# A change to a kernel

A Trainium2 kernel in raw Bass. Each change is traced through the code before it is run; then its result is given, and at the end why.

## The inputs

From the reference program:

~~~python
D_MODEL = 1024
BATCH = 1
SEQ = 512
DEPTH = 1
HEAD_DIM = 64
MOBA_HEADS = 8
MOBA_BLOCK = 256
MOBA_TOPK = 3
SWA_Q_HEADS = 8
SWA_KV_HEADS = 2
SWA_WINDOW = 128
N_REL_BUCKETS = 32
REL_MAX_DISTANCE = 2048
D_FF = 4 * D_MODEL
Q_CHUNK = 128
NORM_EPS = 1e-6
MOBA_WIDTH = MOBA_HEADS * HEAD_DIM
SWA_Q_WIDTH = SWA_Q_HEADS * HEAD_DIM
SWA_KV_WIDTH = SWA_KV_HEADS * HEAD_DIM
N_ATTN_HEADS = MOBA_HEADS + SWA_Q_HEADS
IN_WIDTH = 3 * MOBA_WIDTH + SWA_Q_WIDTH + 2 * SWA_KV_WIDTH + 2 * D_MODEL
kernel_name = "hybrid_moba_swa_gated_block"
_drawn_inputs = setup_inputs
def setup_inputs(seed: int = 0) -> dict:
    key = jax.random.key(seed)
    ks = jax.random.split(key, 20)
    f32 = jnp.float32
    nrm = lambda k, shape, s: jax.random.normal(k, shape, f32) * s
    return {
        "x": nrm(ks[0], (BATCH, SEQ, D_MODEL), 1.0),
        "rel_bias": nrm(ks[1], (N_REL_BUCKETS, N_ATTN_HEADS), 0.5),
        "g_mix": 1.0 + nrm(ks[2], (DEPTH, D_MODEL), 0.02),
        "w_in": nrm(ks[3], (DEPTH, D_MODEL, IN_WIDTH), D_MODEL ** -0.5),
        "b_gate": nrm(ks[4], (DEPTH, 2 * D_MODEL), 0.02),
        "q_norm_a": 1.0 + nrm(ks[5], (DEPTH, HEAD_DIM), 0.02),
        "k_norm_a": 1.0 + nrm(ks[6], (DEPTH, HEAD_DIM), 0.02),
        "q_norm_b": 1.0 + nrm(ks[7], (DEPTH, HEAD_DIM), 0.02),
        "k_norm_b": 1.0 + nrm(ks[8], (DEPTH, HEAD_DIM), 0.02),
        "sinks": nrm(ks[9], (DEPTH, SWA_Q_HEADS), 0.5),
        "w_branch_a": nrm(ks[10], (DEPTH, MOBA_WIDTH, D_MODEL), MOBA_WIDTH ** -0.5),
        "w_branch_b": nrm(ks[11], (DEPTH, SWA_Q_WIDTH, D_MODEL), SWA_Q_WIDTH ** -0.5),
        "w_out": nrm(ks[12], (DEPTH, D_MODEL, D_MODEL), D_MODEL ** -0.5),
        "g_ffn": 1.0 + nrm(ks[13], (DEPTH, D_MODEL), 0.02),
        "w_ff1": nrm(ks[14], (DEPTH, D_MODEL, D_FF), D_MODEL ** -0.5),
        "w_ff2": nrm(ks[15], (DEPTH, D_FF, D_MODEL), D_FF ** -0.5),
    }
def setup_inputs(seed=0):
    import zlib
    import numpy as np
    out = dict(_drawn_inputs(seed))
    spreads = {}
    factors = {'g_mix': 8.0,
     'b_gate': 8.0,
     'q_norm_a': 8.0,
     'k_norm_a': 8.0,
     'q_norm_b': 8.0,
     'k_norm_b': 8.0,
     'sinks': 29.841,
     'g_ffn': 8.669}
    for name, (base, spread) in spreads.items():
        noise = np.random.default_rng([zlib.crc32(name.encode()), seed]).standard_normal(out[name].shape)
        drawn = base * np.exp(spread * noise) if base else spread * noise
        out[name] = __import__('jax').numpy.asarray(drawn.astype(out[name].dtype))
    for name, factor in factors.items():
        out[name] = (out[name] * factor).astype(out[name].dtype)
    return out
~~~

## The kernel

This version passes the check below. Parts that the changes do not touch are left out, as marked.

~~~python
import numpy as np
import concourse.bass as bass
from concourse import mybir
from contextlib import ExitStack
D, S, HD, DFF = 1024, 512, 64, 4096
P = 128
KT = D // P
QT = S // P
NBUCKET, MAXDIST, WINDOW = 32, 2048, 128
EPS = 1e-6
MASK = -1e30
NH = 16
KV_B, V_B = 0, 5
N_QKV, N_GATE, N_BRANCH, N_OUT = 18, 16, 8, 8
G_GATE = N_QKV
G_BRANCH = G_GATE + N_GATE
G_OUT = G_BRANCH + N_BRANCH
G_FF = G_OUT + N_OUT
CHUNKS = 4
PER_CHUNK = 16
N_SLABS = G_FF + CHUNKS * PER_CHUNK
LATE = G_BRANCH + 2
LOOP_FROM = LATE + 2
RAW, WS = 4, 2
FIRST = 2
N_REST = KT // FIRST - 1
WARM_UP = 10
QKV_KIND = ["k", "q", "q", "q", "q", "v"] + ["k", "q"] * 4 + ["v"] * 4
QKV_TILE = [0, 1, 2, 3, 4, 0] + [5, 9, 6, 10, 7, 11, 8, 12] + [1, 2, 3, 4]
K_SLAB = {t: g for g, t in enumerate(QKV_TILE) if QKV_KIND[g] == "k"}
Y_B, Y_A = 1, 9
C_MIX, C_FFN, C_BGATE, C_NORM, C_SINK, N_PAR = 0, 8, 16, 32, 36, 44
T_A, T_B, N_TAB = 0, 640, 1024
STEPS = 4 * NH // 2
def norm_column(slab):
    return C_NORM + (0 if slab < V_B else 2) + (QKV_KIND[slab] == "q")
def build(nc, x_t, slabs, params, table, onehot, tab_dram, out):
    F32, R = mybir.dt.float32, mybir.dt.float32r
    ALU, ACT = mybir.AluOpType, mybir.ActivationFunctionType
    ctx = ExitStack()
    with ctx:
        def sb(name, shape, dt):
            return ctx.enter_context(nc.sbuf_tensor(name, shape, dt))
        def sem(name):
            return ctx.enter_context(nc.semaphore(name))
        w_raw = sb("w_raw", [P, RAW, D], F32)
        w_hi, w_lo = sb("w_hi", [P, WS, D], R), sb("w_lo", [P, WS, D], R)
        x_hi, x_lo = sb("x_hi", [P, KT, S], R), sb("x_lo", [P, KT, S], R)
        qk_hi, qk_lo = sb("qk_hi", [P, 13, S], R), sb("qk_lo", [P, 13, S], R)
        v_parts = sb("v_parts", [P, 5, QT, 4, HD], R)
# ... lines 51 to 62 left out
        bank = [ctx.enter_context(nc.psum_tensor(f"bank{i}", [P, 512], F32)) for i in range(8)]
# ... lines 64 to 74 left out
        tmp_a, tmp_b = probs[:, 0, :], probs[:, 1, :]
        arrived = [sem(f"slab_arrived{i}") for i in range(RAW)]
        x_arrived = [sem(f"x_arrived{i}") for i in range(KT)]
        par_arrived = sem("par_arrived")
        tab_arrived = sem("tab_arrived")
# ... lines 80 to 84 left out
        w_hi_ready, w_lo_ready = sem("w_hi_ready"), sem("w_lo_ready")
        slab_done = sem("slab_done")
        acc_read = sem("acc_read")
        x_hi_ready, x_lo_ready = sem("x_hi_ready"), sem("x_lo_ready")
        xsq_ready, xsum_ready = sem("xsq_ready"), sem("xsum_ready")
        first_arrived = [sem("first_arrived0"), sem("first_arrived1")]
        first_ready = sem("first_ready")
        rest_ready = sem("rest_ready")
# ... lines 93 to 108 left out
        m_hi_ready, m_lo_ready = sem("m_hi_ready"), sem("m_lo_ready")
        x2_arrived = [sem(f"x2_arrived{i}") for i in range(KT)]
        x1_hi_ready, x1_lo_ready = sem("x1_hi_ready"), sem("x1_lo_ready")
        x1sq_ready, x1sum_ready = sem("x1sq_ready"), sem("x1sum_ready")
# ... lines 113 to 117 left out
        def qk_count(slab):
            return sum(kind != "v" for kind in QKV_KIND[:slab])
        def v_count(slab):
            return sum(kind == "v" for kind in QKV_KIND[:slab])
        def read(g):
            return g - N_QKV + 1
        def acc(g):
            return bank[{3: 5, 4: 6, 5: 7}.get(g, g % 3)]
        N_QK, N_V = qk_count(N_QKV), v_count(N_QKV)
        def key_tiles(i, qt):
            return QT - 1 - qt, min(2, qt + 1) if i < 8 else qt + 1
        HEADS = [slice(0, HD), slice(HD, P)]
        def units(step):
            p, qt = step // QT, QT - 1 - step % QT
            return [(2 * step + e, 2 * p + e, e, qt) for e in range(2)]
        def slot(u):
            return (u % 4) ^ 2
        def reversed_tiles(i, qt):
            k0, nk = key_tiles(i, qt)
            return slice(P * k0, P * (k0 + nk))
        def q_tile(i):
            return (1 + i // 2) if i < 8 else (Y_A + i // 2 - 4)
        def k_tile(i):
            return 0 if i < 8 else 5 + i // 2 - 4
        def y_tile(p):
            return (Y_B + p) if p < 4 else (Y_A + p - 4)
        def branch_banks(n):
            return (bank[3], bank[1]) if n % 2 else (bank[0], bank[4])
        def y_bank(e):
            return bank[2] if e else bank[7]
        def y_part(i):
            return store[0:HD, 14 + i % 2, :] if i < NH - 4 else bias_m[0:HD, i % 2, :]
        HALF_TOKENS = [slice(0, S // 2), slice(S // 2, S)]
        block = ctx.enter_context(nc.Block())
        @block.sync
        def _(sp):
            def load_slab(g):
                if g >= RAW:
                    if g < RAW + 2:
                        sp.wait_ge(first_ready, g - RAW + 1)
                    if g > RAW:
                        sp.wait_ge(w_lo_ready, g - RAW)
                    else:
                        sp.wait_ge(rest_ready, N_REST)
                sp.dma_start(w_raw[:, g % RAW, :], slabs[g]).then_inc(arrived[g % RAW], 16)
            def load_first(g):
                sp.dma_start(w_raw[:, g, 0:FIRST * P], slabs[g][:, 0:FIRST * P]).then_inc(first_arrived[g], 16)
            def load_rest(g):
                sp.dma_start(w_raw[:, g, FIRST * P:D], slabs[g][:, FIRST * P:D]).then_inc(arrived[g], 16)
            def load_bias(i):
                if i >= 4:
                    sp.wait_ge(max_ready, 8 * (i // 2 - 1))
                else:
                    sp.wait_ge(tab_stored, 16)
                at, n = (T_B, 2 * P) if i < 8 else (T_A, S)
                src = bass.AP(tensor=tab_dram.tensor, offset=i * N_TAB + at, ap=[[1, P], [1, n]])
                sp.dma_start(bias_m[:, i % 4, 0:n], src).then_inc(bias_arrived[i % 4], 16)
            sp.dma_start(par[:, :], params).then_inc(par_arrived, 16)
            for k in range(KT):
                sp.dma_start(store[:, k, :], x_t[k]).then_inc(x_arrived[k], 16)
                if k == 0:
                    load_first(0)
                if k == 1:
                    load_rest(0)
            load_first(1)
            load_rest(1)
            sp.dma_start(hot, onehot).then_inc(tab_arrived, 16)
            sp.dma_start(tabw[0:NBUCKET, :], table).then_inc(tab_arrived, 16)
            for g in range(2, G_FF):
                if g == 14:
                    sp.wait_ge(tab_copied, 2)
                    sp.dma_start(tab_dram, tab).then_inc(tab_stored, 16)
                if g == 16:
                    for i in range(4):
                        load_bias(i)
                if g >= G_GATE + 7 and (g - G_GATE - 3) % 2 == 0 and g - G_GATE - 3 < NH:
                    load_bias(g - G_GATE - 3)
                    load_bias(g - G_GATE - 2)
                if G_BRANCH + 6 <= g < G_OUT + 6:
                    n = g - G_BRANCH - 6
                    sp.wait_ge(acc_read, read(G_BRANCH + n))
                    sp.dma_start(store[:, n, :], x_t[n]).then_inc(x2_arrived[n], 16)
                load_slab(g)
            with sp.Fori(0, CHUNKS) as c:
                for k in range(PER_CHUNK):
                    g = sp.snap(c * PER_CHUNK + (G_FF + k))
                    sp.wait_ge(w_lo_ready, c * PER_CHUNK + (G_FF + k - RAW))
                    sp.dma_start(w_raw[:, (G_FF + k) % RAW, :],
                                 slabs[bass.ds(g, 1)].rearrange("a p n -> (a p) n")
                                 ).then_inc(arrived[(G_FF + k) % RAW], 16)
            for n in range(KT - 1):
                sp.wait_ge(out_ready, n + 1)
                sp.dma_start(out[n], store[:, 8 + n, :]).then_inc(out_stored, 16)
            for h, part in enumerate(HALF_TOKENS):
                sp.wait_ge(out_ready, KT + h)
                sp.dma_start(out[KT - 1][:, part], store[:, 8 + KT - 1, part]).then_inc(out_stored, 16)
            sp.wait_ge(out_stored, 16 * (KT + 1))
        @block.gpsimd
        def _(pool):
            pool.memset(ident[:, :], 0.0).then_inc(ident_ready, 1)
            pool.wait_ge(ident_ready, 1)
            pool.affine_select(out=ident[:, :], in_=ident[:, :], compare_op=ALU.not_equal, fill=1.0,
                               base=0, pattern=[[-1, P]], channel_multiplier=1).then_inc(ident_ready, 1)
            def split_lo(g, count):
                pool.wait_ge(w_hi_ready, count)
                pool.tensor_tensor(w_lo[:, g % WS, :], w_raw[:, g % RAW, :],
                                   w_hi[:, g % WS, :].bitcast(F32), ALU.subtract).then_inc(w_lo_ready, 1)
            for g in range(2):
                pool.wait_ge(w_hi_ready, 2 * g + 2)
                for k in range(FIRST, KT, FIRST):
                    part = slice(P * k, P * (k + FIRST))
                    pool.tensor_tensor(w_lo[:, g, part], w_raw[:, g, part], w_hi[:, g, part].bitcast(F32),
                                       ALU.subtract).then_inc(w_lo_ready if g and k + FIRST == KT else rest_ready, 1)
            def qk_split_lo(g):
                t, n = QKV_TILE[g], qk_count(g)
                pool.wait_ge(qk_hi_ready, n + 1)
                pool.tensor_tensor(qk_lo[:, t, :], pre[n % 2], qk_hi[:, t, :].bitcast(F32),
                                   ALU.subtract).then_inc(qk_lo_ready, 1)
            def normalise(step):
                for u, i, e, qt in units(step):
                    n = P * key_tiles(i, qt)[1]
                    pool.wait_ge(rec_ready, step + 1)
                    pool.tensor_scalar(probs[:, u % 4, 0:n], probs[:, u % 4, 0:n], rec[:, u % 8:u % 8 + 1], 1.0,
                                       ALU.mult, ALU.mult).then_inc(probs_ready, 1)
            def y_lo(p):
                pool.wait_ge(y_hi_ready, p + 1)
                pool.tensor_tensor(qk_lo[:, y_tile(p), :], y_both[:, :], qk_hi[:, y_tile(p), :].bitcast(F32),
                                   ALU.subtract).then_inc(y_lo_ready, 1)
            for s in range(2, G_GATE + 2):
                split_lo(s, s + 3)
                g = s - 4 if s <= V_B + 3 else s - 3
                if 0 <= g < N_QKV and QKV_KIND[g] != "v":
                    qk_split_lo(g)
            for step in range(STEPS + 1):
                if step >= 1:
                    normalise(step - 1)
                if step >= 3 and step % 2:
                    s = G_GATE + 2 + (step - 3) // 2
                    split_lo(s, s + 3)
                if step >= 8 and step % 4 == 0:
                    y_lo(step // 4 - 2)
            split_lo(G_BRANCH + 1, G_BRANCH + 4)
            split_lo(LATE + 1, LATE + 4)
            with pool.Fori(0, (N_SLABS - LOOP_FROM) // RAW) as c:
                for k in range(RAW):
                    split_lo(LOOP_FROM + k, c * RAW + (LOOP_FROM + k + 3))
        @block.scalar
        def _(act):
            def split_hi(g, c=None):
                at = 0 if c is None else c * PER_CHUNK
                act.wait_ge(arrived[g % RAW], 16 * (g // RAW + 1) + (0 if c is None else c * (16 * PER_CHUNK // RAW)))
                if g >= WS:
                    act.wait_ge(slab_done, at + (g - WS + 1))
                act.activation(w_hi[:, g % WS, :], w_raw[:, g % RAW, :], ACT.Copy).then_inc(w_hi_ready, 1)
            def hi_part(g, part, loaded):
                act.wait_ge(loaded, 16)
                act.activation(w_hi[:, g, part], w_raw[:, g, part], ACT.Copy).then_inc(w_hi_ready, 1)
            act.preload_act_table_set("natural_log_exp_and_others")
            act.wait_ge(par_arrived, 16)
            for k in range(KT):
                if k == 1:
                    hi_part(0, slice(0, FIRST * P), first_arrived[0])
                if k == 2:
                    hi_part(0, slice(FIRST * P, D), arrived[0])
                act.wait_ge(x_arrived[k], 16)
                act.activation(x_hi[:, k, :], store[:, k, :], ACT.Copy,
                               scale=par[:, C_MIX + k:C_MIX + k + 1]).then_inc(x_hi_ready, 1)
            hi_part(1, slice(0, FIRST * P), first_arrived[1])
            hi_part(1, slice(FIRST * P, D), arrived[1])
            for k in range(KT):
                if k == 3:
                    split_hi(2)
                if k > 4:
                    act.wait_ge(xsum_ready, k - 4)
                act.activation(xsq[k % 4] if k else x_sum, store[:, k, :], ACT.Square).then_inc(xsq_ready, 1)
            def qkv_square(g):
                if QKV_KIND[g] != "v":
                    n = qk_count(g)
                    act.wait_ge(slab_done, g + 1)
                    if n:
                        act.wait_ge(sq_lo_ready, n)
                        act.wait_ge(ss_done, n)
                    act.activation(sq_hi, acc(g)[:, :], ACT.Square).then_inc(sq_ready, 1)
                    act.activation(sq, acc(g)[:, :], ACT.Square).then_inc(sq_ready, 1)
            def power(out_, square, in_, ready, count):
                act.activation(out_, in_, ACT.Ln).then_inc(ready, 1)
                act.wait_ge(ready, count - 2)
                act.activation(out_, out_, ACT.Exp, scale=-0.5).then_inc(ready, 1)
                act.wait_ge(ready, count - 1)
                act.activation(square, out_, ACT.Square).then_inc(ready, 1)
            def qkv_hi(g):
                t = QKV_TILE[g]
                if QKV_KIND[g] != "v":
                    act.wait_ge(pre_ready, qk_count(g) + 1)
                    n = qk_count(g) % 2
                    act.activation(qk_hi[:, t, :], pre[n], ACT.Copy).then_inc(qk_hi_ready, 1)
                else:
                    act.wait_ge(vt_done, v_count(g) + 1)
                    act.activation(v_parts[:, t, :, 0::2, :],
                                   bank[5][:, :].rearrange("p (t e d) -> p t e d", t=QT, e=2),
                                   ACT.Copy).then_inc(v_hi_ready, 1)
            def qkv_root(g):
                if QKV_KIND[g] != "v":
                    n = qk_count(g)
                    act.wait_ge(ss_read, n + 1)
                    if n:
                        act.wait_ge(fix_ready, 2 * n)
                    power(root, root_sq, mean_sq, root_ready, 3 * n + 3)
            for g in range(N_QKV):
                if g and QKV_KIND[g - 1] == "v":
                    qkv_hi(g - 1)
                if g == 1:
                    split_hi(3)
                if g == 2:
                    qkv_square(3)
                elif g not in (3, 4, 7):
                    qkv_square(g)
                if g in (2, 3, 5):
# ... lines 336 to 368 left out
            def probs_t_hi(step):
                for u, i, e, qt in units(step):
                    keys = reversed_tiles(i, qt)
                    act.wait_ge(pt_done, u + 1)
                    act.activation(pt_hi[:, slot(u), keys], bank[5 + e][:, keys], ACT.Copy).then_inc(pt_hi_ready, 1)
            def gate(n):
                for j in (n, 8 + n):
                    act.wait_ge(acc_read, read(G_GATE + j))
                    act.activation(store[:, j, :], store[:, j, :], ACT.Sigmoid,
                                   bias=par[:, C_BGATE + j:C_BGATE + j + 1]).then_inc(gate_ready, 1)
            def y_parts(p):
                for i in (2 * p, 2 * p + 1):
                    act.wait_ge(pv_done, i + 1)
                    if p:
                        act.wait_ge(y_sum_ready, i - 1)
                    act.activation(y_part(i), y_bank(i % 2)[HD:P, :], ACT.Copy).then_inc(y_part_ready, 1)
            def y_hi(p):
                act.wait_ge(y_sum_ready, 2 * p + 2)
                act.activation(qk_hi[:, y_tile(p), :], y_both[:, :], ACT.Copy).then_inc(y_hi_ready, 1)
# ... lines 388 to 406 left out
            for n in range(N_BRANCH):
# ... lines 408 to 410 left out
                act.wait_ge(m_ready, n + 1)
                act.activation(x_hi[:, n, :], tmp_a, ACT.Copy).then_inc(m_hi_ready, 1)
            for n in range(N_OUT):
                act.wait_ge(acc_read, read(G_OUT + n))
# ... lines 415 to 419 left out
                act.activation((tmp_a, tmp_b)[n % 2] if n else r_all[:, :], store[:, n, :],
                               ACT.Square).then_inc(x1sq_ready, 1)
            def up(j, c, last=False):
                g = G_FF + j
                at = c * PER_CHUNK
                act.wait_ge(slab_done, at + (g + 1))
                act.activation(tmp_a, bank[g % 2][:, :], ACT.Relu).then_inc(relu_ready, 1)
                if isinstance(c, int):
                    split_hi(g + 2 + c * PER_CHUNK)
                else:
                    split_hi(g + 2, c)
                act.wait_ge(acc_read, at + read(g))
                act.activation(x_hi[:, j, :], tmp_b, ACT.Copy).then_inc(u_hi_ready, 1)
            act.wait_ge(x1sum_ready, N_OUT - 1)
            with act.Fori(0, CHUNKS - 1) as c:
# ... lines 435 to 441 left out
                split_hi(N_SLABS - 8 + n + 2)
        @block.vector
        def _(dve):
            dve.memset(ones[:, :], 1.0 / D).then_inc(const_ready, 1)
            for a in range(2):
                for b in range(2):
                    last = dve.memset(head_ones[HD * a:HD * (a + 1), HD * b:HD * (b + 1)].bitcast(F32),
                                      1.0 / HD if a == b else 0.0)
            last.then_inc(const_ready, 1)
            dve.memset(tabw[NBUCKET:NBUCKET + 1, :], MASK).then_inc(const_ready, 1)
            dve.wait_ge(par_arrived, 16)
            for a in (1, 3):
                col = par[:, C_NORM + a:C_NORM + a + 1]
                dve.tensor_scalar(col, col, HD ** -0.5, None, ALU.mult).then_inc(par_ready, 1)
            sinks = par[:, C_SINK:C_SINK + 8]
            dve.tensor_scalar(sinks, sinks, -1.0, None, ALU.mult).then_inc(par_ready, 1)
            def split_first(g):
                part = slice(0, FIRST * P)
                dve.wait_ge(w_hi_ready, 2 * g + 1)
                dve.tensor_tensor(w_lo[:, g, part], w_raw[:, g, part], w_hi[:, g, part].bitcast(F32),
                                  ALU.subtract).then_inc(first_ready, 1)
            for k in range(KT):
                if k == 1:
                    split_first(0)
                dve.wait_ge(x_hi_ready, k + 1)
                dve.scalar_tensor_tensor(out=x_lo[:, k, :], in0=store[:, k, :],
                                         scalar=par[:, C_MIX + k:C_MIX + k + 1],
                                         in1=x_hi[:, k, :].bitcast(F32), op0=ALU.mult,
                                         op1=ALU.subtract).then_inc(x_lo_ready, 1)
            split_first(1)
            for k in range(1, KT):
                dve.wait_ge(xsq_ready, k + 1)
                if k > 1:
                    dve.wait_ge(xsum_ready, k - 1)
                dve.tensor_tensor(x_sum, x_sum, xsq[k % 4], ALU.add).then_inc(xsum_ready, 1)
            def refine(out_, root_, square, x, ready, count):
                dve.scalar_tensor_tensor(out=out_, in0=square, scalar=-0.5, in1=x, op0=ALU.mult,
                                         op1=ALU.mult).then_inc(ready, 1)
                dve.wait_ge(ready, count - 1)
                dve.scalar_tensor_tensor(out=out_, in0=out_, scalar=1.5, in1=root_, op0=ALU.add,
                                         op1=ALU.mult).then_inc(ready, 1)
            def qk_split_squares(g):
                if QKV_KIND[g] != "v":
                    n = qk_count(g)
                    dve.wait_ge(sq_ready, 2 * n + 2)
                    if n:
                        dve.wait_ge(ss_done, n)
                    dve.tensor_tensor(sq_lo, sq, sq_hi.bitcast(F32), ALU.subtract).then_inc(sq_lo_ready, 1)
            def qk_mean(g):
                if QKV_KIND[g] != "v":
                    n = qk_count(g)
                    dve.wait_ge(ss_done, n + 1)
                    if n == 0:
                        dve.wait_ge(ms_done, 1)
                        dve.tensor_scalar(r_inv_sq, bank[6][:, :], EPS, None, ALU.add).then_inc(ms_ready, 1)
                        dve.wait_ge(ms_ready, 1)
                    else:
                        dve.wait_ge(fix_ready, 2 * n)
                    dve.scalar_tensor_tensor(out=mean_sq, in0=r_inv_sq, scalar=EPS, in1=bank[3 + n % 2][:, :],
                                             op0=ALU.mult, op1=ALU.add).then_inc(ss_read, 1)
            def qk_refine(g):
                if QKV_KIND[g] != "v":
                    n = qk_count(g)
                    dve.wait_ge(root_ready, 3 * n + 3)
                    if n:
                        dve.wait_ge(pre_ready, n)
                    refine(fix, root, root_sq, mean_sq, fix_ready, 2 * n + 2)
            def qk_norm(g):
                if QKV_KIND[g] != "v":
                    n = qk_count(g)
                    dve.wait_ge(fix_ready, 2 * n + 2)
                    if n >= 2:
                        dve.wait_ge(qk_lo_ready, n - 1)
                    dve.wait_ge(par_ready, 2)
                    c = norm_column(g)
                    to = pre[n % 2][:, ::-1] if QKV_KIND[g] == "k" else pre[n % 2]
                    dve.scalar_tensor_tensor(out=to, in0=acc(g)[:, :], scalar=par[:, c:c + 1],
                                             in1=fix, op0=ALU.mult, op1=ALU.mult).then_inc(pre_ready, 1)
            def v_scale(g):
                if QKV_KIND[g] == "v":
                    n = v_count(g)
                    dve.wait_ge(slab_done, g + 1)
                    dve.wait_ge(r_ready, 2)
                    if n:
                        dve.wait_ge(v_lo_ready, n)
                    dve.tensor_tensor(pre_v[:, ::-1], acc(g)[:, :], r_all[:, :], ALU.mult).then_inc(pre_v_ready, 1)
            def v_split_lo(g):
                if QKV_KIND[g] == "v":
                    t = QKV_TILE[g]
                    dve.wait_ge(v_hi_ready, v_count(g) + 1)
                    dve.tensor_tensor(v_parts[:, t, :, 1::2, :],
                                      bank[5][:, :].rearrange("p (t e d) -> p t e d", t=QT, e=2),
                                      v_parts[:, t, :, 0::2, :].bitcast(F32),
                                      ALU.subtract).then_inc(v_lo_ready, 1)
            for g in range(N_QKV):
                if g and QKV_KIND[g - 1] == "v":
# ... lines 538 to 555 left out
            def scores_max(u, i, e, qt):
                n = P * key_tiles(i, qt)[1]
                dve.wait_ge(scores_done, u + 1)
                if qt == QT - 1:
                    dve.wait_ge(bias_arrived[i % 4], 16 * (i // 4 + 1))
                if u >= 4:
                    dve.wait_ge(pt_done, u - 3)
                dve.tensor_tensor_reduce(
                    out=probs[:, u % 4, 0:n], in0=bank[3 + e][:, 0:n], in1=bias_m[:, i % 4, 0:n],
                    scale=-1.0, scalar=par[:, C_SINK + i:C_SINK + i + 1] if i < 8 else 3e38,
                    op0=ALU.add, op1=ALU.min, accum_out=neg[:, u % 8:u % 8 + 1]).then_inc(max_ready, 1)
            def reciprocals(step):
                dve.wait_ge(exp_ready, 2 * step + 2)
                c = 2 * step % 8
                dve.reciprocal(rec[:, c:c + 2], den[:, c:c + 2]).then_inc(rec_ready, 1)
            def probs_t_lo(u, i, e, qt):
                keys = reversed_tiles(i, qt)
                dve.wait_ge(pt_hi_ready, u + 1)
                dve.tensor_tensor(pt_lo[:, slot(u), keys], bank[5 + e][:, keys], pt_hi[:, slot(u), keys].bitcast(F32),
                                  ALU.subtract).then_inc(pt_lo_ready, 1)
            def gate_scale(j):
                dve.wait_ge(slab_done, G_GATE + j + 1)
                dve.tensor_tensor(store[:, j, :], bank[j % 2][:, :], r_all[:, :],
                                  ALU.mult).then_inc(acc_read, 1)
            def y_sums(p):
                for i in (2 * p, 2 * p + 1):
                    dve.wait_ge(y_part_ready, i + 1)
                    if p:
                        dve.wait_ge(y_lo_ready, p)
                    dve.tensor_tensor(y_both[HEADS[i % 2], :], y_bank(i % 2)[0:HD, :], y_part(i),
                                      ALU.add).then_inc(y_sum_ready, 1)
            def y_lo(p):
                dve.wait_ge(y_hi_ready, p + 1)
                dve.tensor_tensor(qk_lo[:, y_tile(p), :], y_both[:, :], qk_hi[:, y_tile(p), :].bitcast(F32),
                                  ALU.subtract).then_inc(y_lo_ready, 1)
            dve.wait_ge(par_ready, 3)
            for step in range(STEPS + 2):
# ... lines 593 to 607 left out
            for n in range(N_BRANCH):
                g = G_BRANCH + n
                dve.wait_ge(slab_done, g + 1)
                dve.wait_ge(gate_ready, 2 * n + 2)
                if n:
# ... lines 613 to 617 left out
                if g + 2 == LATE:
                    dve.wait_ge(w_hi_ready, LATE + 3)
                    dve.wait_ge(w_lo_ready, LATE - 1)
                    dve.tensor_tensor(w_lo[:, LATE % WS, :], w_raw[:, LATE % RAW, :],
                                      w_hi[:, LATE % WS, :].bitcast(F32), ALU.subtract).then_inc(w_lo_ready, 1)
                dve.wait_ge(part_ready, n + 1)
                dve.wait_ge(acc_read, read(g))
                dve.tensor_tensor(tmp_a, tmp_a, tmp_b, ALU.add).then_inc(m_ready, 1)
                dve.wait_ge(m_hi_ready, n + 1)
                dve.tensor_tensor(x_lo[:, n, :], tmp_a, x_hi[:, n, :].bitcast(F32),
                                  ALU.subtract).then_inc(m_lo_ready, 1)
            for n in range(N_OUT):
                g = G_OUT + n
                dve.wait_ge(slab_done, g + 1)
                dve.wait_ge(x2_arrived[n], 16)
                dve.tensor_tensor(store[:, n, :], bank[5 + n % 2][:, :], store[:, n, :],
# ... lines 634 to 636 left out
                dve.scalar_tensor_tensor(out=qk_lo[:, n, :], in0=store[:, n, :],
                                         scalar=par[:, C_FFN + n:C_FFN + n + 1],
                                         in1=qk_hi[:, n, :].bitcast(F32), op0=ALU.mult,
                                         op1=ALU.subtract).then_inc(x1_lo_ready, 1)
                if n:
                    dve.wait_ge(x1sq_ready, n + 1)
# ... lines 643 to 646 left out
            def up(j, c):
                g = G_FF + j
                dve.wait_ge(relu_ready, c * 8 + (j + 1))
                if j:
                    dve.wait_ge(u_lo_ready, c * 8 + j)
                dve.tensor_tensor(tmp_b, tmp_a, tmp_a, ALU.mult).then_inc(acc_read, 1)
                dve.wait_ge(u_hi_ready, c * 8 + (j + 1))
                dve.tensor_tensor(x_lo[:, j, :], tmp_b, x_hi[:, j, :].bitcast(F32),
                                  ALU.subtract).then_inc(u_lo_ready, 1)
            with dve.Fori(0, CHUNKS - 1) as c:
                for j in range(8):
                    up(j, c)
                for n in range(8):
                    g = G_FF + 8 + n
                    dve.wait_ge(slab_done, c * PER_CHUNK + (g + 1))
                    dve.tensor_tensor(store[:, 8 + n, :], bank[g % 2][:, :], store[:, 8 + n, :],
                                      ALU.add).then_inc(acc_read, 1)
# ... lines 664 to 669 left out
            for n in range(8):
# ... lines 671 to 677 left out
                for h, part in enumerate(HALF_TOKENS if n == 7 else [slice(0, S)]):
                    if n < 7 or h:
                        dve.wait_ge(slab_done, g + 1)
                    else:
                        dve.wait_ge(half_done, 1)
                    if n:
                        dve.wait_ge(out_ready, n)
                    dve.tensor_tensor(tmp_a[:, part], bank[2 if h else g % 2][:, part], r_all[:, part],
                                      ALU.mult).then_inc(acc_read, 1)
                    dve.wait_ge(acc_read, read(g) + h)
                    dve.tensor_tensor(o[:, part], tmp_a[:, part], o[:, part], ALU.add).then_inc(out_ready, 1)
        @block.tensor
        def _(pe):
            def products(out_, pairs, start, stop):
                last = None
                for a, (wh, wl, xh, xl) in enumerate(pairs):
                    first, end = start and a == 0, stop and a == len(pairs) - 1
                    pe.matmul(out_, wh, xh, start=first, stop=False)
                    pe.matmul(out_, wh, xl, start=False, stop=False)
                    last = pe.matmul(out_, wl, xh, start=False, stop=end)
                return last
            def weight(g, kt):
                c = slice(P * kt, P * kt + P)
                return w_hi[:, g % WS, c], w_lo[:, g % WS, c]
            def slab_part(g, acc, moving, kts, start=True, stop=True):
                return products(acc[:, :], [weight(g, kt) + moving(kt) for kt in kts], start, stop)
            def from_x(kt):
                return x_hi[:, kt, :], x_lo[:, kt, :]
            def from_qk(kt):
                return qk_hi[:, kt, :], qk_lo[:, kt, :]
            def head_norm_sum(g):
                n = qk_count(g)
                pe.wait_ge(sq_lo_ready, n + 1)
                if n >= 2:
                    pe.wait_ge(ss_read, n - 1)
                o = bank[3 + n % 2][:, :]
                pe.matmul(o, head_ones, sq_hi, start=True, stop=False)
                pe.matmul(o, head_ones, sq_lo, start=False, stop=True).then_inc(ss_done, 1)
            def v_transpose(g):
                pe.wait_ge(pre_v_ready, v_count(g) + 1)
                if v_count(g):
                    pe.wait_ge(v_lo_ready, v_count(g))
                for t in range(QT):
                    last = pe.transpose(bank[5][:, P * t:P * t + P], pre_v[:, P * t:P * t + P], ident[:, :])
                last.then_inc(vt_done, 1)
            def after(g):
                if QKV_KIND[g] == "v":
                    v_transpose(g)
                else:
                    head_norm_sum(g)
            def qkv_read(g):
                if QKV_KIND[g] == "v":
                    pe.wait_ge(pre_v_ready, v_count(g) + 1)
                else:
                    pe.wait_ge(pre_ready, qk_count(g) + 1)
            def mean_square(total, out_):
                return pe.matmul(out_[:, :], ones[:, :].to_broadcast([P, P]), total, start=True, stop=True)
            pe.wait_ge(const_ready, 1)
            for _ in range(WARM_UP):
                pe.matmul(bank[7][:, 0:P], ones[:, :].to_broadcast([P, P]), ones[:, :].to_broadcast([P, P]), start=True, stop=True)
            pe.wait_ge(const_ready, 3)
            pe.wait_ge(ident_ready, 2)
            AFTER = {2: 7, 3: 6, 4: 5, 5: 6, 6: 7, 7: 7, 8: 5, 9: 4, 10: 4, 11: 4, 12: 4, 13: 4, 14: 4}
            for g in range(N_QKV):
                if g > 1:
                    pe.wait_ge(w_lo_ready, g)
                if g > 8:
                    qkv_read(g - 3)
                elif g > 5:
                    qkv_read(g - 6)
                if g == 4:
                    pe.wait_ge(ms_ready, 1)
                for kt in range(KT):
                    if g < 2:
                        if kt < FIRST:
                            pe.wait_ge(first_ready, g + 1)
                        elif g and kt >= KT - FIRST:
                            pe.wait_ge(w_lo_ready, 1)
                        else:
                            pe.wait_ge(rest_ready, N_REST * g + kt // FIRST)
                    if g == 0:
                        pe.wait_ge(x_lo_ready, kt + 1)
                    last = slab_part(g, acc(g), from_x, [kt], kt == 0, kt == KT - 1)
                    if g == 2 and kt == 2:
                        pe.wait_ge(xsum_ready, KT - 1)
                        mean_square(x_sum, bank[6]).then_inc(ms_done, 1)
                        after(0)
                    if g == 8 and kt == 6:
                        pe.wait_ge(tab_arrived, 32)
                        qkv_read(4)
                        qkv_read(5)
                        pe.matmul(bank[7][0:NH, :], tabw, hot[:, 0:S], start=True, stop=True)
                        pe.matmul(bank[6][0:NH, :], tabw, hot[:, S:N_TAB], start=True,
                                  stop=True).then_inc(tab_done, 1)
                    if g == V_B + 1 and kt == 5:
                        qkv_read(3)
                    if g >= 2 and kt == AFTER.get(g, 3 if QKV_KIND[g - 1] != "v" else 5):
                        after(g - 1)
                last.then_inc(slab_done, 1)
            def scores(step):
                if step:
                    pe.wait_ge(max_ready, 2 * step)
                for a in range(3):
                    for u, i, e, qt in units(step):
                        k0, nk = key_tiles(i, qt)
                        q = (qk_lo if a == 1 else qk_hi)[HEADS[e], q_tile(i), P * qt:P * qt + P]
                        k = (qk_lo if a == 2 else qk_hi)[HEADS[e], k_tile(i), P * k0:P * (k0 + nk)]
                        last = pe.matmul(bank[3 + e][:, 0:P * nk], q, k, start=(a == 0), stop=(a == 2))
                        if a == 2:
                            last.then_inc(scores_done, 1)
            def probs_transpose(step):
                for u, i, e, qt in units(step):
                    pe.wait_ge(probs_ready, u + 1)
                    if u >= 2:
                        pe.wait_ge(pt_lo_ready, u - 1)
                    k0, nk = key_tiles(i, qt)
                    for j in range(nk):
                        r = P * (k0 + j)
                        last = pe.transpose(bank[5 + e][:, r:r + P], probs[:, u % 4, P * j:P * j + P], ident[:, :])
                    last.then_inc(pt_done, 1)
            def values(step):
                for (u, i, e, high), (_, _, _, low) in zip(units(step - 1), units(step)):
                    pe.wait_ge(pt_lo_ready, u + 3)
                    if high == QT - 1 and i >= 2:
                        pe.wait_ge(y_sum_ready, i - 1)
                    v = 0 if i < 8 else 1 + i // 2 - 4
                    of = {qt: set(range(key_tiles(i, qt)[0], sum(key_tiles(i, qt)))) for qt in (low, high)}
                    shared = sorted(of[low] & of[high])
                    work = [(r, low, 2) for r in shared] + [(r, qt, 1) for qt in (low, high)
                                                            for r in sorted(of[qt] - set(shared))]
                    for r, qt, count in work:
                        at = e if qt == low else e + 2
                        slots, qs = slice(at, at + 2 * count - 1, 2), slice(P * qt, P * (qt + count))
                        keys = slice(P * r, P * r + P)
                        both = v_parts[:, v, r, 2 * e:2 * e + 2, :].rearrange("p a d -> p (a d)")
                        pe.matmul(y_bank(e)[:, qs], both, pt_hi[:, slots, keys],
                                  start=(count == 2 and r == shared[0]), stop=False, skip_group_check=True)
                        last = pe.matmul(y_bank(e)[0:HD, qs], v_parts[:, v, r, 2 * e, :], pt_lo[:, slots, keys],
                                         start=False, stop=((r, qt, count) == work[-1]), skip_group_check=True)
                    if low == 0:
                        last.then_inc(pv_done, 1)
            def gate_part(j, kts, stop):
                g = G_GATE + j
                if kts[0] == 0:
                    pe.wait_ge(w_lo_ready, g)
                    if j < 2:
                        qkv_read(g - 3)
                    else:
                        pe.wait_ge(acc_read, read(g - 2))
                last = slab_part(g, bank[j % 2], from_x, kts, kts[0] == 0, stop)
                if stop:
                    last.then_inc(slab_done, 1)
            pe.wait_ge(qk_lo_ready, N_QK)
            for step in range(STEPS):
# ... lines 832 to 842 left out
            def branch_b(n, kts=(0, 1, 2, 3)):
                g = G_BRANCH + n
                if kts[0] == 0:
                    pe.wait_ge(w_lo_ready, g)
                    if n == 0:
                        pe.wait_ge(acc_read, read(g - 2))
                    elif n == 1:
                        pe.wait_ge(max_ready, 2 * STEPS)
                    else:
                        pe.wait_ge(acc_read, read(g - 2))
                slab_part(g, branch_banks(n)[0], lambda kt: from_qk(Y_B + kt), kts, kts[0] == 0, kts[-1] == 3)
            def branch_a(n, kts):
                last = slab_part(G_BRANCH + n, branch_banks(n)[1], lambda kt: from_qk(Y_A + kt - 4), kts,
                                 kts[0] == 4, kts[-1] == 7)
                if kts[-1] == 7:
                    last.then_inc(slab_done, 1)
            probs_transpose(STEPS - 2)
            branch_b(0)
# ... lines 861 to 874 left out
            for n in range(N_OUT):
                g = G_OUT + n
                pe.wait_ge(w_lo_ready, g)
                if n >= 2:
                    pe.wait_ge(acc_read, read(g - 2))
                for kt in range(KT):
                    if n == 0:
                        pe.wait_ge(m_lo_ready, kt + 1)
                    last = slab_part(g, bank[5 + n % 2], from_x, [kt], kt == 0, kt == KT - 1)
                last.then_inc(slab_done, 1)
            def feed_forward(c, last_chunk=False):
                at = c * PER_CHUNK
                for j in range(8):
                    g = G_FF + j
                    pe.wait_ge(w_lo_ready, at + g)
                    pe.wait_ge(acc_read, at + read(g - 2))
                    for kt in range(KT):
                        if j == 0:
                            pe.wait_ge(x1_lo_ready, kt + 1)
                        last = slab_part(g, bank[g % 2], from_qk, [kt], kt == 0, kt == KT - 1)
                    last.then_inc(slab_done, 1)
                for n in range(8):
                    g = G_FF + 8 + n
                    pe.wait_ge(w_lo_ready, at + g)
                    pe.wait_ge(acc_read, at + read(g - 2))
                    if last_chunk and n == 7:
# ... lines 901 to 905 left out
                    for kt in range(KT):
                        if n == 0:
                            pe.wait_ge(u_lo_ready, c * 8 + (kt + 1))
                        last = slab_part(g, bank[g % 2], from_x, [kt], kt == 0, kt == KT - 1)
                    last.then_inc(slab_done, 1)
            with pe.Fori(0, CHUNKS - 1) as c:
                feed_forward(c)
# ... lines 913 to 915 left out
def rel_bucket(n):
    n = np.maximum(n, 0)
    exact = NBUCKET // 2
    nf = np.maximum(n, 1).astype(np.float32)
    large = exact + (np.log(nf / np.float32(exact)) / np.float32(np.log(MAXDIST / exact))
                     * np.float32(NBUCKET - exact)).astype(np.int32)
    return np.where(n < exact, n, np.minimum(large, NBUCKET - 1))
def distance_onehot():
    hot = np.zeros((NBUCKET + 1, N_TAB), np.float32)
    for at, n, limit in ((T_A, T_B, S), (T_B, N_TAB - T_B, WINDOW)):
        d = np.arange(n) - (P - 1)
        row = np.where((d >= 0) & (d < limit), rel_bucket(d), NBUCKET)
        hot[row, at + np.arange(n)] = 1.0
    return hot
def as_slabs(w):
    n = w.shape[1] // P
    return w.reshape(KT, P, n, P).transpose(2, 1, 0, 3).reshape(n, P, D)
def kernel(**inputs):
# ... lines 934 to 949 left out
    slabs = np.concatenate([as_slabs(w_qkv), as_slabs(w_branch), as_slabs(a["w_out"][0]),
                            np.concatenate([ff1, ff2], axis=1).reshape(CHUNKS * PER_CHUNK, P, D)])
    def columns(v):
        return v.reshape(-1, P).T
    def twice(v):
        return np.tile(v.reshape(-1, 1), (2, 1))
    params = np.concatenate(
        [columns(a["g_mix"]), columns(a["g_ffn"]), columns(a["b_gate"]), twice(a["k_norm_b"]),
         twice(a["q_norm_b"]), twice(a["k_norm_a"]), twice(a["q_norm_a"]),
         np.tile(a["sinks"].reshape(1, 8)[:, order_b], (P, 1))], axis=1)
# ... lines 960 to 967 left out
    aps = [nc.dram_tensor(k, v.shape, F32, kind="ExternalInput").ap() for k, v in arrays.items()]
    tab_dram = nc.dram_tensor("tab_dram", (NH, N_TAB), F32, kind="Internal").ap()
    out = nc.dram_tensor("out", (KT, P, S), F32, kind="ExternalOutput").ap()
# ... lines 971 to 974 left out
~~~

## The check

Each version is built for the chip and then run in the instruction-level simulator with its race detector on. The run must end, and the outputs must be finite and agree with the reference within bounds. A version can fail by a data race, a semaphore race, a deadlock, NaN or inf, wrong values, a read of memory that it has not written, or a refusal by the build. The simulator fills memory that was never written with NaN and refuses most reads of bytes that still belong to an earlier tile. The race detector takes semaphore waits and drains, with what follows from them, as order. Queue order serves between TensorE's matmuls and transposes, except in the row-tile case below; on another engine it does not order a compute instruction's write after an earlier compute instruction's read, whatever the distance. It also counts as data races, when nothing orders them, two engines on one PSUM bank and 32-partition quadrant, reads included; two matmuls from different row tiles of one tiling mode into one bank and quadrant; and two Pool instructions in which different Q7 cores both read or both write the same 16 partitions, the cores being counted from each operand's start partition. A wait on an engine's compute instruction covers its earlier compute instructions. Most reads of SBUF or PSUM bytes last written under another tensor's name are refused, padding included.

## Change 1, to the kernel above

~~~diff
--- before.py
+++ after.py
@@ -23,7 +23,6 @@
 LOOP_FROM = LATE + 2
 RAW, WS = 4, 2
 FIRST = 2
-N_REST = KT // FIRST - 1
 WARM_UP = 10
 QKV_KIND = ["k", "q", "q", "q", "q", "v"] + ["k", "q"] * 4 + ["v"] * 4
 QKV_TILE = [0, 1, 2, 3, 4, 0] + [5, 9, 6, 10, 7, 11, 8, 12] + [1, 2, 3, 4]
@@ -148,6 +147,10 @@
         def y_part(i):
             return store[0:HD, 14 + i % 2, :] if i < NH - 4 else bias_m[0:HD, i % 2, :]
         HALF_TOKENS = [slice(0, S // 2), slice(S // 2, S)]
+        def load_first(engine, g):
+            engine.dma_start(w_raw[:, g, 0:FIRST * P], slabs[g][:, 0:FIRST * P]).then_inc(first_arrived[g], 16)
+        def load_rest(engine, g):
+            engine.dma_start(w_raw[:, g, FIRST * P:D], slabs[g][:, FIRST * P:D]).then_inc(arrived[g], 16)
         block = ctx.enter_context(nc.Block())
         @block.sync
         def _(sp):
@@ -155,15 +158,10 @@
                 if g >= RAW:
                     if g < RAW + 2:
                         sp.wait_ge(first_ready, g - RAW + 1)
-                    if g > RAW:
+                        sp.wait_ge(rest_ready, g - RAW + 1)
+                    else:
                         sp.wait_ge(w_lo_ready, g - RAW)
-                    else:
-                        sp.wait_ge(rest_ready, N_REST)
                 sp.dma_start(w_raw[:, g % RAW, :], slabs[g]).then_inc(arrived[g % RAW], 16)
-            def load_first(g):
-                sp.dma_start(w_raw[:, g, 0:FIRST * P], slabs[g][:, 0:FIRST * P]).then_inc(first_arrived[g], 16)
-            def load_rest(g):
-                sp.dma_start(w_raw[:, g, FIRST * P:D], slabs[g][:, FIRST * P:D]).then_inc(arrived[g], 16)
             def load_bias(i):
                 if i >= 4:
                     sp.wait_ge(max_ready, 8 * (i // 2 - 1))
@@ -175,12 +173,8 @@
             sp.dma_start(par[:, :], params).then_inc(par_arrived, 16)
             for k in range(KT):
                 sp.dma_start(store[:, k, :], x_t[k]).then_inc(x_arrived[k], 16)
-                if k == 0:
-                    load_first(0)
-                if k == 1:
-                    load_rest(0)
-            load_first(1)
-            load_rest(1)
+            load_first(sp, 1)
+            load_rest(sp, 1)
             sp.dma_start(hot, onehot).then_inc(tab_arrived, 16)
             sp.dma_start(tabw[0:NBUCKET, :], table).then_inc(tab_arrived, 16)
             for g in range(2, G_FF):
@@ -218,16 +212,10 @@
             pool.wait_ge(ident_ready, 1)
             pool.affine_select(out=ident[:, :], in_=ident[:, :], compare_op=ALU.not_equal, fill=1.0,
                                base=0, pattern=[[-1, P]], channel_multiplier=1).then_inc(ident_ready, 1)
-            def split_lo(g, count):
+            def split_lo(g, count, lots=1):
                 pool.wait_ge(w_hi_ready, count)
                 pool.tensor_tensor(w_lo[:, g % WS, :], w_raw[:, g % RAW, :],
-                                   w_hi[:, g % WS, :].bitcast(F32), ALU.subtract).then_inc(w_lo_ready, 1)
-            for g in range(2):
-                pool.wait_ge(w_hi_ready, 2 * g + 2)
-                for k in range(FIRST, KT, FIRST):
-                    part = slice(P * k, P * (k + FIRST))
-                    pool.tensor_tensor(w_lo[:, g, part], w_raw[:, g, part], w_hi[:, g, part].bitcast(F32),
-                                       ALU.subtract).then_inc(w_lo_ready if g and k + FIRST == KT else rest_ready, 1)
+                                   w_hi[:, g % WS, :].bitcast(F32), ALU.subtract).then_inc(w_lo_ready, lots)
             def qk_split_lo(g):
                 t, n = QKV_TILE[g], qk_count(g)
                 pool.wait_ge(qk_hi_ready, n + 1)
@@ -244,7 +232,7 @@
                 pool.tensor_tensor(qk_lo[:, y_tile(p), :], y_both[:, :], qk_hi[:, y_tile(p), :].bitcast(F32),
                                    ALU.subtract).then_inc(y_lo_ready, 1)
             for s in range(2, G_GATE + 2):
-                split_lo(s, s + 3)
+                split_lo(s, s + 3, 2 if s == 2 else 1)
                 g = s - 4 if s <= V_B + 3 else s - 3
                 if 0 <= g < N_QKV and QKV_KIND[g] != "v":
                     qk_split_lo(g)
@@ -272,6 +260,8 @@
             def hi_part(g, part, loaded):
                 act.wait_ge(loaded, 16)
                 act.activation(w_hi[:, g, part], w_raw[:, g, part], ACT.Copy).then_inc(w_hi_ready, 1)
+            load_first(act, 0)
+            load_rest(act, 0)
             act.preload_act_table_set("natural_log_exp_and_others")
             act.wait_ge(par_arrived, 16)
             for k in range(KT):
@@ -460,15 +450,23 @@
                 dve.wait_ge(w_hi_ready, 2 * g + 1)
                 dve.tensor_tensor(w_lo[:, g, part], w_raw[:, g, part], w_hi[:, g, part].bitcast(F32),
                                   ALU.subtract).then_inc(first_ready, 1)
+            def split_rest(g):
+                part = slice(FIRST * P, D)
+                dve.wait_ge(w_hi_ready, 2 * g + 2)
+                dve.tensor_tensor(w_lo[:, g, part], w_raw[:, g, part], w_hi[:, g, part].bitcast(F32),
+                                  ALU.subtract).then_inc(rest_ready, 1)
             for k in range(KT):
                 if k == 1:
                     split_first(0)
+                if k == 2:
+                    split_rest(0)
                 dve.wait_ge(x_hi_ready, k + 1)
                 dve.scalar_tensor_tensor(out=x_lo[:, k, :], in0=store[:, k, :],
                                          scalar=par[:, C_MIX + k:C_MIX + k + 1],
                                          in1=x_hi[:, k, :].bitcast(F32), op0=ALU.mult,
                                          op1=ALU.subtract).then_inc(x_lo_ready, 1)
             split_first(1)
+            split_rest(1)
             for k in range(1, KT):
                 dve.wait_ge(xsq_ready, k + 1)
                 if k > 1:
@@ -738,6 +736,22 @@
             pe.wait_ge(const_ready, 3)
             pe.wait_ge(ident_ready, 2)
             AFTER = {2: 7, 3: 6, 4: 5, 5: 6, 6: 7, 7: 7, 8: 5, 9: 4, 10: 4, 11: 4, 12: 4, 13: 4, 14: 4}
+            def low_x(kt, stop):
+                pe.wait_ge(x_lo_ready, kt + 1)
+                return pe.matmul(acc(0)[:, :], weight(0, kt)[0], x_lo[:, kt, :], start=False, stop=stop)
+            for kt in range(KT):
+                high, low = weight(0, kt)
+                pe.wait_ge(w_hi_ready, 1 if kt < FIRST else 2)
+                pe.wait_ge(x_hi_ready, kt + 1)
+                pe.matmul(acc(0)[:, :], high, x_hi[:, kt, :], start=(kt == 0), stop=False)
+                if kt < FIRST:
+                    pe.wait_ge(first_ready, 1)
+                else:
+                    pe.wait_ge(rest_ready, 1)
+                pe.matmul(acc(0)[:, :], low, x_hi[:, kt, :], start=False, stop=False)
+                if kt:
+                    low_x(kt - 1, False)
+            low_x(KT - 1, True).then_inc(slab_done, 1)
             for g in range(N_QKV):
                 if g > 1:
                     pe.wait_ge(w_lo_ready, g)
@@ -747,16 +761,14 @@
                     qkv_read(g - 6)
                 if g == 4:
                     pe.wait_ge(ms_ready, 1)
+                if g == 0:
+                    continue
                 for kt in range(KT):
-                    if g < 2:
+                    if g == 1:
                         if kt < FIRST:
-                            pe.wait_ge(first_ready, g + 1)
-                        elif g and kt >= KT - FIRST:
-                            pe.wait_ge(w_lo_ready, 1)
+                            pe.wait_ge(first_ready, 2)
                         else:
-                            pe.wait_ge(rest_ready, N_REST * g + kt // FIRST)
-                    if g == 0:
-                        pe.wait_ge(x_lo_ready, kt + 1)
+                            pe.wait_ge(rest_ready, 2)
                     last = slab_part(g, acc(g), from_x, [kt], kt == 0, kt == KT - 1)
                     if g == 2 and kt == 2:
                         pe.wait_ge(xsum_ready, KT - 1)
~~~

### Trace

1. The diff, in order.
- `N_REST` is deleted.
- `load_first` and `load_rest` move out of the sync block and take an engine. They write `w_raw[:, g, :]` and increment `first_arrived[g]` and `arrived[g]`.
- `load_slab`: g = 4, 5 wait on `first_ready` and `rest_ready` at g-3; g >= 6 wait on `w_lo_ready` at g-4.
- SP loads only slab 1 in parts. The scalar queue loads slab 0, before the table preload.
- Pool loses the loop splitting slabs 0 and 1. `split_lo` gains `lots`, and slab 2 adds 2 to `w_lo_ready`.
- DVE gains `split_rest(0)` and `split_rest(1)`, each writing 768 columns of `w_lo` and adding 1 to `rest_ready`.
- PE: slab 0 becomes its own loop into `bank[0]`, with each x_lo product one tile late. The main loop skips g = 0, and g = 1 waits for `first_ready` 2 and `rest_ready` 2.

2. Do the `w_lo_ready` counts still match? Before, slab 0 added nothing, slab 1 added 1 and slab 2 added 1, so slab g ended at value g. Now slabs 0 and 1 add nothing and slab 2 adds 2, so the value goes 0, 2, then 3 with slab 3. PE at g = 2 does `pe.wait_ge(w_lo_ready, g)` with 2, which slab 2 supplies. SP at g = 6 waits for 2, and at g = 7 for 3. The late DVE wait `w_lo_ready, LATE - 1` keeps its meaning. The only printed wait for 1 was on PE and is removed. The counts close.

3. Is an increment of 2 on a Pool instruction legal? The Trainium skill's overview lists "compute semaphores by 1" beside 16 for DMAs. It does not describe a refusal of another amount on an engine instruction, and nothing printed shows one. This is a residual risk of a build refusal, not a finding. One completion raising the value by 2 creates no wait that a different increment could meet.

4. Slab 0's DMAs on the scalar queue. The operands are DRAM to SBUF, plain copies of the same dtype, which the Trainium skill's DMA page allows from ACT. `first_arrived[0]` gets 16 from the columns 0:256 load; `arrived[0]` gets 16 from columns 256:1024. The DMAs have separate semaphores, so neither wait can be met by the other's partial count.
Can `arrived[0]` be raised by slab 4 on SP before the wait for 16? Slab 4 waits `rest_ready` >= 1, which follows `split_rest(0)`, which waits `w_hi_ready` >= 2, which follows ACT's wait on `arrived[0]`. The second 16 comes strictly later, and `split_hi(4)` waits for 32. That also orders the two DMA writes of slot 0.

5. `w_hi_ready` order on ACT: at k = 1 the first part of slab 0 gives 1; at k = 2 the rest gives 2; after the x loop slab 1 gives 3 and 4; `split_hi(2)` gives 5. DVE's `split_first` waits 1 and 3, `split_rest` waits 2 and 4. Pool's `split_lo(2, 5, 2)` waits 5. Each value names the right part. The DVE operands are `w_lo` in its own dtype, `w_raw` and `w_hi` viewed as F32, all SBUF starting at partition 0, as legal as in `split_first`.

6. Reuse of `w_raw`. Slot 0 is read by ACT (two copies) and DVE (two subtractions). Slab 4 waits `first_ready` 1 and `rest_ready` 1; ACT's reads precede through `w_hi_ready`. Slab 5 waits both at 2, covering slot 1. Slab 6 needs slab 2's Pool subtraction, value 2. Later g keep `w_lo_ready` g-4, for example g = 20 waits 16. No reader is missed.

7. Reuse of `w_hi` and `w_lo`. Slab 2 takes slot 0. `split_hi(2)` waits `slab_done` >= 1; PE raised it after waiting `first_ready` 1 and `rest_ready` 1, so DVE's reads of `w_hi[0]` and writes of `w_lo[0]` are done, as are PE's own reads. Pool then overwrites `w_lo[0]` after `w_hi_ready` 5. Slab 3 takes slot 1 after `slab_done` >= 2; PE's g = 1 passes `first_ready` 2 at kt 0 and `rest_ready` 2 at kt 2. Moving the split from Pool to DVE therefore leaves no unordered write.

8. The PE loop by hand. kt = 0: waits `w_hi_ready` 1 and `x_hi_ready` 1; high times x_hi[0] with start; waits `first_ready` 1; low times x_hi[0]; no x_lo product yet. kt = 1: the two products, then `low_x(0)` after `x_lo_ready` 1. kt = 2: waits `w_hi_ready` 2, `x_hi_ready` 3, `rest_ready` 1, then `low_x(1)`. kt = 7: the two products, then `low_x(6)`. Last, `low_x(7, True)` waits `x_lo_ready` 8 and raises `slab_done`.
That is 24 matmuls, all three products for eight tiles, one start and one stop. `acc(0)` is `bank[0]`, whereas the warm-up used `bank[7]`. The Trainium skill's PSUM page says that a start clears the written bits of the bank, and only one start occurs here; the others add. The sum order differs at rounding level only.

9. Do unread values or Python names break? `weight` and `acc` are defined before use. `for g` at 0 reaches `continue` before any use of `last`; g = 1 assigns it. The g = 2 block calls `after(0)`, which needs `sq_lo_ready` 1 and so `slab_done` 1, which the new loop supplies. `slab_done` then climbs 1, 2, 3 as before. Remaining uses of `N_REST` in the left-out lines cannot be seen.

10. Can the start deadlock? ACT issues its DMAs, then copies x[0], w part, x[1], w rest, x[2] on, and waits only on DMAs. DVE does x_lo[0], `split_first(0)`, x_lo[1], `split_rest(0)`, x_lo[2] on; each needs an earlier ACT step. PE's waits need only these two. ACT's `split_hi(2)` at k = 3 of the squares waits for slab 0, which needs x_lo through tile 7; DVE produces that before its sums. DVE's `split_rest(1)` needs `w_hi_ready` 4, which ACT issues before any square. DVE then consumes squares 1 and 2, already issued. SP stops at slab 4 only after slabs 2 and 3 are queued. No cycle.

11. Semaphore races on `rest_ready`: both increments come from DVE, 1 then 2. The waits for 1 mean slab 0, for 2 slab 1, with DVE a strict FIFO by the Trainium skill's tensor engine page, so neither can be met by the wrong one. Pool's removed waits guarded only its removed subtractions; `split_lo(2)` carries its own.

12. Weighing: no printed line leaves a read, write or count uncovered. The riskiest new access is Pool's overwrite of `w_lo[0]` for slab 2 after DVE wrote it; it closes through `act.wait_ge(slab_done, ...)` in `split_hi(2)` and `pool.wait_ge(w_hi_ready, count)`. The remaining doubt is the increment of 2. The expectation is that the version passes.

Verdict before the run: it passes the check (chance of passing: 88 in 100).

### Result

The version passed the check. It also gave the right result on a Trainium2 chip.

## Why change 1 passed

A near version failed with a semaphore race:

~~~text
SemaphoreRace: Pool (I-383) increments semaphore 124:w_lo_ready from 1 to 2 and is not ordered after SP (I-72)'s wait for it >= 1, which can be met by DVE (I-1777) (incremented it to 1) and also by this update: on hardware the wait may pass after either.
~~~

From that version to this one:

~~~diff
--- before.py
+++ after.py
@@ -159,8 +159,7 @@
                     if g < RAW + 2:
                         sp.wait_ge(first_ready, g - RAW + 1)
-                    if g > RAW:
+                        sp.wait_ge(rest_ready, g - RAW + 1)
+                    else:
                         sp.wait_ge(w_lo_ready, g - RAW)
-                    else:
-                        sp.wait_ge(rest_ready, 1)
                 sp.dma_start(w_raw[:, g % RAW, :], slabs[g]).then_inc(arrived[g % RAW], 16)
             def load_bias(i):
@@ -214,8 +213,8 @@
             pool.affine_select(out=ident[:, :], in_=ident[:, :], compare_op=ALU.not_equal, fill=1.0,
                                base=0, pattern=[[-1, P]], channel_multiplier=1).then_inc(ident_ready, 1)
-            def split_lo(g, count):
+            def split_lo(g, count, lots=1):
                 pool.wait_ge(w_hi_ready, count)
                 pool.tensor_tensor(w_lo[:, g % WS, :], w_raw[:, g % RAW, :],
-                                   w_hi[:, g % WS, :].bitcast(F32), ALU.subtract).then_inc(w_lo_ready, 1)
+                                   w_hi[:, g % WS, :].bitcast(F32), ALU.subtract).then_inc(w_lo_ready, lots)
             def qk_split_lo(g):
                 t, n = QKV_TILE[g], qk_count(g)
@@ -234,5 +233,5 @@
                                    ALU.subtract).then_inc(y_lo_ready, 1)
             for s in range(2, G_GATE + 2):
-                split_lo(s, s + 3)
+                split_lo(s, s + 3, 2 if s == 2 else 1)
                 g = s - 4 if s <= V_B + 3 else s - 3
                 if 0 <= g < N_QKV and QKV_KIND[g] != "v":
@@ -456,5 +455,5 @@
                 dve.wait_ge(w_hi_ready, 2 * g + 2)
                 dve.tensor_tensor(w_lo[:, g, part], w_raw[:, g, part], w_hi[:, g, part].bitcast(F32),
-                                  ALU.subtract).then_inc(w_lo_ready if g else rest_ready, 1)
+                                  ALU.subtract).then_inc(rest_ready, 1)
             for k in range(KT):
                 if k == 1:
@@ -770,5 +769,5 @@
                             pe.wait_ge(first_ready, 2)
                         else:
-                            pe.wait_ge(w_lo_ready, 1)
+                            pe.wait_ge(rest_ready, 2)
                     last = slab_part(g, acc(g), from_x, [kt], kt == 0, kt == KT - 1)
                     if g == 2 and kt == 2:
~~~

The easiest place to break was the handover of slab 1's low part from Pool to DVE. In the near version DVE's `split_rest(1)` incremented `w_lo_ready` to 1, and Pool's `split_lo(2, 5)` incremented it next. Before slab 5's load, SP waited `w_lo_ready` >= 1; that is SP's only wait on this semaphore with value 1, so it is I-72.

Pool's subtraction waits for `w_hi_ready` 5. That follows `slab_done` 1, which needs DVE's `split_rest(0)` and x_lo work but not `split_rest(1)`. Pool could therefore raise the count first, and SP could overwrite columns 256 to 1023 of `w_raw[:, 1, :]` before DVE reads them; `first_ready` 2 covers only columns 0 to 255. PE's wait for 1 had the same weakness, though the message names only SP's. The rule, from the message: a wait that either of two unordered increments can meet is a race.

Here `.then_inc(rest_ready, 1)` keeps both rest splits on DVE's own semaphore; SP waits `rest_ready, g - RAW + 1` (2 for slab 5) and PE `rest_ready, 2`. Pool's first update of `w_lo_ready` adds 2, so later values still match slab numbers. In the kernel before the change, Pool made both increments, in order.

The trace in hindsight. Steps 2, 6 and 11 decided it: the counts agree, slab 5 waits `rest_ready` 2, and only DVE raises that semaphore. The trace never asked whether two engines raise `w_lo_ready` early, which was the real danger, and step 12 ranked another access as riskiest.

Step 2 is false in "The only printed wait for 1 was on PE": before the change SP at g = 5 also waited `w_lo_ready, g - RAW`, which is 1. Step 10 is false in "PE's waits need only these two": `pe.wait_ge(ident_ready, 2)` before the loop is met by Pool.

Step 3's doubt is settled: an increment of 2 on a Pool instruction built, passed the check and gave the right result on the chip. Step 9's doubt about unseen uses of `N_REST` is settled by the build.

To carry over. When part of a job moves to another engine, check that its increments do not land on a semaphore the old engine still raises, unless the two increments are ordered or the one that a wait does not count is ordered after that wait; a matching total does not show which increment met a wait.
